# A change to a kernel

A Trainium2 kernel in raw Bass. Each change is traced through the code before it is run; then its result is given, and at the end why.

## The inputs

From the reference program:

~~~python
D_MODEL = 1024
BATCH = 1
SEQ = 256
DEPTH = 2
N_MIXERS = 2
N_SSM_LAYERS = (DEPTH + 1) // 2
N_ATTN_LAYERS = DEPTH // 2
RMS_EPS = 1e-6
SSM_GROUP = 16
SSM_GROUPS = D_MODEL // SSM_GROUP
SSM_STATE = 64
STEP_MIN = 1e-3
STEP_MAX = 1e-1
ATTN_HEAD_DIM = 64
ATTN_HEADS = D_MODEL // ATTN_HEAD_DIM
DILATED_GROUPS = ((128, 1), (512, 4), (2048, 16))
N_DIL_GROUPS = len(DILATED_GROUPS)
QKV_COLS = N_DIL_GROUPS * 3 * ATTN_HEADS * ATTN_HEAD_DIM
ATTN_BLOCK = 128
ROPE_THETA = 10000.0
PEER_HEADS = 8
PEER_N_KEYS = 128
PEER_N_EXPERTS = PEER_N_KEYS * PEER_N_KEYS
PEER_KEY_DIM = 256
PEER_HALF = PEER_KEY_DIM // 2
PEER_TOPK = 16
PEER_CHUNK = 128
kernel_name = "hybrid_s5_dilated_attn_peer"
_drawn_inputs = setup_inputs
def setup_inputs(seed: int = 0) -> dict:
    key = jax.random.key(seed)
    ks = jax.random.split(key, 20)
    f32 = jnp.float32
    nrm = jax.random.normal
    nA, nB = N_SSM_LAYERS, N_ATTN_LAYERS
    G, P, H = SSM_GROUPS, SSM_STATE, SSM_GROUP
    x = nrm(ks[0], (BATCH, SEQ, D_MODEL), f32)
    norm_mix = 1.0 + 0.02 * nrm(ks[1], (DEPTH, D_MODEL), f32)
    norm_ffn = 1.0 + 0.02 * nrm(ks[2], (DEPTH, D_MODEL), f32)
    norm_final = 1.0 + 0.02 * nrm(ks[3], (D_MODEL,), f32)
    s5_lam_re = -0.5 + 0.01 * nrm(ks[4], (nA, G, P), f32)
    s5_lam_im = jnp.pi * jnp.arange(P, dtype=f32) + 0.01 * nrm(ks[5], (nA, G, P), f32)
    s5_log_step = jax.random.uniform(ks[6], (nA, G), f32,
                                     minval=math.log(STEP_MIN), maxval=math.log(STEP_MAX))
    s5_b_re = nrm(ks[7], (nA, G, P, H), f32) * (2 * H) ** -0.5
    s5_b_im = nrm(ks[8], (nA, G, P, H), f32) * (2 * H) ** -0.5
    s5_c_re = nrm(ks[9], (nA, G, H, P), f32) * (2 * P) ** -0.5
    s5_c_im = nrm(ks[10], (nA, G, H, P), f32) * (2 * P) ** -0.5
    s5_d = nrm(ks[11], (nA, D_MODEL), f32)
    s5_w_glu = nrm(ks[12], (nA, D_MODEL, 2 * D_MODEL), f32) * D_MODEL ** -0.5
    attn_w_qkv = nrm(ks[13], (nB, D_MODEL, QKV_COLS), f32) * D_MODEL ** -0.5
    attn_w_o = nrm(ks[14], (nB, ATTN_HEADS * ATTN_HEAD_DIM, D_MODEL), f32) * (
        ATTN_HEADS * ATTN_HEAD_DIM) ** -0.5
    peer_w_q = nrm(ks[15], (DEPTH, D_MODEL, PEER_HEADS * PEER_KEY_DIM), f32) * D_MODEL ** -0.5
    peer_sub_keys = nrm(ks[16], (DEPTH, PEER_HEADS, 2, PEER_N_KEYS, PEER_HALF), f32) * PEER_HALF ** -0.5
    peer_u = nrm(ks[17], (DEPTH, PEER_N_EXPERTS, D_MODEL), f32) * D_MODEL ** -0.5
    peer_v = nrm(ks[18], (DEPTH, PEER_N_EXPERTS, D_MODEL), f32) * PEER_HEADS ** -0.5
    return {"x": x, "norm_mix": norm_mix, "norm_ffn": norm_ffn, "norm_final": norm_final,
            "s5_lam_re": s5_lam_re, "s5_lam_im": s5_lam_im, "s5_log_step": s5_log_step,
            "s5_b_re": s5_b_re, "s5_b_im": s5_b_im, "s5_c_re": s5_c_re, "s5_c_im": s5_c_im,
            "s5_d": s5_d, "s5_w_glu": s5_w_glu, "attn_w_qkv": attn_w_qkv, "attn_w_o": attn_w_o,
            "peer_w_q": peer_w_q, "peer_sub_keys": peer_sub_keys, "peer_u": peer_u,
            "peer_v": peer_v}
def setup_inputs(seed=0):
    import zlib
    import numpy as np
    out = dict(_drawn_inputs(seed))
    spreads = {}
    factors = {}
    for name, (base, spread) in spreads.items():
        noise = np.random.default_rng([zlib.crc32(name.encode()), seed]).standard_normal(out[name].shape)
        drawn = base * np.exp(spread * noise) if base else spread * noise
        out[name] = __import__('jax').numpy.asarray(drawn.astype(out[name].dtype))
    for name, factor in factors.items():
        out[name] = (out[name] * factor).astype(out[name].dtype)
    return out
~~~

## The kernel

This version passes the check below. Parts that the changes do not touch are left out, as marked.

~~~python
from collections import namedtuple
from contextlib import ExitStack
import numpy as np
import concourse.bass as bass
from concourse import mybir
F32 = mybir.dt.float32
U32 = mybir.dt.uint32
ALU = mybir.AluOpType
ACT = mybir.ActivationFunctionType
AX = mybir.AxisListType
P = 128
D = 1024
SEQ = 256
NC = SEQ // P
KT = D // P
# ... lines 16 to 22 left out
HEADS, DH = 16, 64
DILATED = ((128, 1), (512, 4), (2048, 16))
NG = len(DILATED)
PH, NKEYS, TOPK = 8, 128, 16
QUARTERS = 4
QH, QHP = PH // QUARTERS, 2 * PH // QUARTERS
# ... lines 29 to 33 left out
QUAD = 4
TG = P // QUAD
QUADS = STEPS // QUAD
QPQ = QUADS // QUARTERS
BLOCK = 512
# ... lines 39 to 52 left out
TopK = namedtuple("TopK", "stop itop itopf best pos posi posj posij posf gsum grec found gex S2 cand eq")
# ... lines 54 to 57 left out
def norm_event(layer, c, ffn):
    return 4 * layer + 2 * c + ffn
def build(nc, x, gains, lam, b_in, b_state, c_out, d_skip, w_glu, w_qkv, w_o, w_q, keys, experts, consts,
          masks, out):
    ctx = ExitStack()
    with ctx:
# ... lines 64 to 67 left out
        X = sb("X", [P, NC, D])
        H = sb("H", [P, D])
        Hrep = sb("Hrep", [P, QUAD, D])
        hT = sb("hT", [P, KT, P])
        gT = sb("gT", [P, KT, P])
        gains_at = [sb("gain_mix", [P, D]), sb("gain_ffn", [P, D])]
# ... lines 74 to 79 left out
        lay = sb("lay", [P, NC, 2, QUAD, QUADS])
# ... lines 81 to 86 left out
        S = sb("S", [P, 2, 2, TG])
        zs = sb("zs", [P, 5, PAIRS])
        conv = sb("conv", [P, KT, 32])
        stat = sb("stat", [P, 8])
# ... lines 91 to 96 left out
        ps = ctx.enter_context(nc.psum_tensor("ps", [P, 8, 512], F32))
# ... lines 98 to 131 left out
        sig = view(area, 12288, D)
        craw = view(ringmem, 0, 2, PAIRS, GH)
        small = view(ringmem, 1024, 28, PAIRS)
        tmpc = view(ringmem, 2048, 4, PAIRS, GH)
        BS = wt[:, 0, 0:4, :].rearrange("p k n -> p (k n)").rearrange(
            "p (i w c) -> p i w c", i=PAIRS, w=2)
        wq_ring = [view(ringmem, 4096 * i, KT, BLOCK) for i in (2, 3)]
        wglu = [wt[:, 1]] + [view(ringmem, 4096 * i, KT, BLOCK) for i in (1, 2, 3)]
        (lre, lim, step, xr, sn, cs, lr, li, lm1, dn, rdn, ta, tb, tc, td, cre, cim, cre2, cim2, absf,
# ... lines 141 to 146 stand in the diff
        def top_k_places(small, big):
            best, pos, posi, posj = [view(small, 192 + 32 * i, QH, TOPK) for i in range(4)]
            return TopK(stop=view(small, 0, QHP, TOPK), itop=view(small, 64, QHP, TOPK).bitcast(U32),
                        itopf=view(small, 128, QHP, TOPK), best=best, pos=pos.bitcast(U32),
                        posi=posi.bitcast(U32), posj=posj.bitcast(U32),
                        posij=view(small, 256, 2, QSTEPS).bitcast(U32),
                        posf=view(small, 320, 2 * QSTEPS), gsum=view(small, 416, QH),
                        grec=view(small, 418, QH), found=view(small, 420, 2, QSTEPS),
                        gex=view(small, 384, QH, TOPK), S2=view(big, 0, QHP, NKEYS),
# ... lines 156 to 168 left out
        QT = view(area, 9216, NG, 4, P)
# ... lines 170 to 183 left out
        h_half = sem("h_half")
# ... lines 185 to 191 left out
        gain_in = [sem("gain_mix_in"), sem("gain_ffn_in")]
# ... lines 193 to 196 left out
        glu_used = sem("glu_used")
        wq_in = [sem(f"wq_in{i}") for i in range(2)]
        wq_used = sem("wq_used")
# ... lines 200 to 203 left out
        root_ready = sem("root_ready")
        normed = sem("normed")
        turned = sem("turned")
# ... lines 207 to 241 left out
        glu_done = sem("glu_done")
# ... lines 243 to 247 left out
        gate_exp = sem("gate_exp")
# ... lines 249 to 252 left out
        hrep_ready = sem("hrep_ready")
# ... lines 254 to 280 left out
        class Gather:
            def __init__(self, slot):
                self.slot, self.done = slot, 0
            def at(self, phase, n):
                if phase is None:
                    return
                end = STEPS * phase + 2 * min(n, PAIRS_G)
                while self.done < end:
                    self.slot(self.done)
                    self.done += 1
# ... lines 291 to 295 left out
        def event(ph, i, heads=(0, QH)):
            if ph == 0 and i == 0:
                return heads[1]
            last_phase = ph == 2 * NC - 1 and (i > 0 or heads[1] > 1)
            return QUARTERS * ph + i + 2 + last_phase
        FIRST = [(0, 0, (h, h + 1)) for h in range(QH)]
        LAST = [(2 * NC - 1, 0, (h, h + 1)) for h in range(QH)]
        BANKS0 = (5, 6, 7, 4)
# ... lines 304 to 323 left out
        def _(sp):
            def load_gain(n):
                which = n % 2
                sp.dma_start(gains_at[which][:, :],
                             gains[n:n + 1, :].to_broadcast([P, D])).then_inc(gain_in[which], 16)
# ... lines 329 to 332 left out
            sp.dma_start(X[:, 0, :], x[0:P, :]).then_inc(x_in[0], 16)
# ... lines 334 to 338 left out
            def weights(layer, c, first, last):
                for i in range(first, last):
                    n = item(layer, c, i)
                    if layer == 0:
                        src = w_glu[i] if i < WQ0 else w_q[0, i - WQ0]
                    elif i < WO:
                        src = w_qkv[i]
                    elif i < WQ1:
                        src = w_o[i - WO]
                    else:
                        src = w_q[1, i - WQ1]
# ... lines 350 to 355 left out
                    sp.dma_start(wt[:, n % 2].rearrange("p k n -> p (k n)"), src).then_inc(w_in[n % 2], 16)
            def next_gain(e, n):
                sp.wait_ge(normed, e + 1)
# ... lines 359 to 365 left out
            sp.dma_start(X[:, 1, :], x[P:2 * P, :]).then_inc(x_in[1], 16)
            weights(0, 0, 5, 6)
            sp.wait_ge(glu_used, 4)
            for i in range(2):
                sp.dma_start(wq_ring[i].rearrange("p k n -> p (k n)"), w_q[0, 2 + i]).then_inc(wq_in[i], 16)
            weights(0, 1, 0, 1)
            next_gain(norm_event(0, 1, 0), 2)
            sp.wait_ge(idx_ready, event(0, QUARTERS - 1))
            weights(0, 1, 1, 8)
            next_gain(norm_event(0, 1, 1), 3)
# ... lines 376 to 383 left out
            next_gain(norm_event(1, 1, 0), 4)
            for c in range(NC):
                sp.wait_ge(out_ready, c + 1)
                sp.dma_start(out[c * P:(c + 1) * P, :], H[:, :]).then_inc(out_done, 16)
            sp.wait_ge(out_done, 16 * NC)
        @block.tensor
        def _(pe):
            def slot(s):
# ... lines 392 to 395 left out
                n, j = divmod(at, QUAD)
# ... lines 397 to 404 left out
                                         start=(n == 0), stop=(n == QUADS - 1), skip_group_check=True)
                last.then_inc(v_pe, 1)
            g = Gather(slot)
            def spread_block(phase, u, bank, behind):
                j, half = divmod(u, 2)
                rows_j = slice(TG * j, TG * (j + 1))
                if behind is not None:
# ... lines 412 to 420 stand in the diff
                    if SPREAD_TO[u] == 4:
                        pe.wait_ge(best_ready, event(phase, 0))
                    spread_block(phase, u, SPREAD_TO[u], SPREAD_BEHIND[u])
            def phase_end(phase):
                g.at(phase, PAIRS_G - 2)
                spread_next(phase + 1, (4, 5))
                g.at(phase, PAIRS_G - 1)
                spread_next(phase + 1, (6,))
                g.at(phase, PAIRS_G)
                spread_next(phase + 1, (7,))
            def turn(src, event):
                pe.wait_ge(normed, event + 1)
                for k in range(KT):
                    last = pe.transpose(ps[:, 2 + k // 4, (k % 4) * P:(k % 4 + 1) * P],
                                        src[:, k * P:(k + 1) * P], ident)
# ... lines 436 to 443 stand in the diff
                        last = pe.transpose(ps[:, 2 + half, (k % 4) * P:(k % 4 + 1) * P],
                                            src[:, k * P:(k + 1) * P], ident)
                    if half == 0:
                        last.then_inc(half_turned, 1)
                last.then_inc(turned, 1)
            def project(n, bank, act):
                pe.wait_ge(w_in[n % 2], 16 * (n // 2 + 1))
                for k in range(KT):
                    last = pe.matmul(ps[:, bank, :], act[:, k, :], wt[:, n % 2, k, :], start=(k == 0),
                                     stop=(k == KT - 1))
                last.then_inc(w_used, 1)
            def project_turned(n, bank, second_half=None, parts=(0, 1, 2, 3), done=None, w=None,
                               opens=True, ends=True):
                if w is None:
                    pe.wait_ge(w_in[n % 2], 16 * (n // 2 + 1))
                    w = wt[:, n % 2]
                for k in range(KT):
                    if k == KT // 2 and second_half is not None:
                        pe.wait_ge(hT_ready, second_half + 1)
                    for m in parts:
                        last = pe.matmul(ps[:, bank, m * P:(m + 1) * P], w[:, k, m * P:(m + 1) * P],
                                         hT[:, k, :], start=(opens and k == 0 and m == parts[0]),
                                         stop=(k == KT - 1), skip_group_check=True)
                if ends:
                    last.then_inc(done or w_used, 1)
            def peer_scores(gphase, layer, c, at_norm, at_wq):
                e, ph = norm_event(layer, c, 1), NC * layer + c
                g.at(gphase, at_norm + 2)
                turn(H, e)
# ... lines 473 to 475 left out
                for i in range(QUARTERS + 1):
# ... lines 477 to 481 left out
                    if i < QUARTERS:
                        project_turned(item(layer, c, (WQ0, WQ1)[layer] + i), 4 + i)
# ... lines 484 to 487 left out
            def last_first_scores(gphase, ph, e, at_wq):
# ... lines 489 to 491 left out
                project_turned(n, 4, parts=(0, 1), done=first_q)
# ... lines 493 to 496 left out
                project_turned(n, 5, parts=(2, 3))
# ... lines 498 to 500 left out
            def score_quarter(ph, i, heads=(0, QH)):
                pe.wait_ge(q_copied, event(ph, i, heads))
                bank = 4 + i + (heads == (1, 2))
                for m in range(2 * heads[0], 2 * heads[1]):
# ... lines 505 to 508 left out
            def last_scores():
                for i in range(1, QUARTERS):
                    n = item(1, NC - 1, WQ1 + i)
                    for half in range(2):
# ... lines 513 to 515 left out
                        project_turned(n, 4 + i, parts=(2 * half, 2 * half + 1), opens=(half == 0),
# ... lines 517 to 532 left out
            def s5_bu(c, m):
# ... lines 534 to 536 left out
                if m == ST // 2:
                    pe.wait_ge(hT_ready, norm_event(0, c, 0) + 1)
                for weights, half in ((WB, 1), (LB, 0)):
                    if c == 0 and half == 0:
                        pe.wait_ge(lb_ready, m + 1)
                    for i in range(2):
                        for r in range(2):
                            for q in range(PPT):
                                quad, at = slice(32 * q, 32 * (q + 1)), r * P + i * HALF
                                last = pe.matmul(ps[:, 4 + q, at:at + HALF],
                                                 weights[quad, 2 * m + i, r, :],
                                                 hT[quad, 2 * m + i, half * HALF:(half + 1) * HALF],
# ... lines 549 to 564 left out
            def s5_y(c, k):
# ... lines 566 to 581 left out
                for q in range(PPT):
                    quad = slice(32 * q, 32 * (q + 1))
                    last = pe.matmul(ps[quad, 2, 0:HALF], conv[quad, k, :], hT[quad, k, 0:HALF],
# ... lines 585 to 610 left out
            def first_scores():
                e = norm_event(0, 0, 1)
                turn_halves(H, e, 1)
                pe.wait_ge(half_copied, 2)
                def score(count, bank, i, parts=(0, 1, 2, 3)):
                    pe.wait_ge(q_copied, count)
                    for m in parts:
                        last = pe.matmul(ps[:, bank, m * P:(m + 1) * P], qT[:, i % 2, m, :],
                                         keysT[:, QHP * i + m, :], start=True, stop=True,
                                         skip_group_check=True)
                    last.then_inc(score_done, 1)
                project_turned(item(0, 0, WQ0), 4, e, parts=(0, 1), done=first_q)
# ... lines 623 to 641 stand in the diff
                pe.wait_ge(lamT_ready, 1)
                lam_to_channels(0)
                lam_to_channels(1)
                turn_halves(H, norm_event(0, 0, 0), 0)
                pe.wait_ge(half_copied, 1)
                pe.wait_ge(wb_in, 16)
                s5_bu(0, 0)
# ... lines 649 to 653 left out
                pe.wait_ge(hT_ready, norm_event(0, 0, 0) + 1)
# ... lines 655 to 666 left out
                    if k == KT - 2:
                        pe.wait_ge(bu_used, ST)
                        for n in range(k - 1):
                            glu_rest(n)
                glu_first(KT - 2, KT + 1)
                for n in range(KT - 3, KT - 1):
                    glu_rest(n)
# ... lines 674 to 679 stand in the diff
                pe.wait_ge(best_ready, event(0, 1))
                pe.wait_ge(score_copied, 1)
                s5_bu(c, 0)
                open_y()
                for m in range(ST):
                    g.at(gphase, S5_AT[m] + (1 if m else 2))
                    if m + 1 < ST:
# ... lines 687 to 763 left out
            def layer1(gphase, c):
                e = norm_event(1, c, 0)
                g.at(gphase, 1)
                pe.wait_ge(hrep_ready, 2 * QUAD * (gphase + 1))
                turn(H, e)
                for half in range(2):
                    base = QKV_AT[half]
                    for j in range(11):
                        g.at(gphase, base + j)
                        n = 9 * (2 * c + half) + j
                        if j < 9:
# ... lines 775 to 782 left out
                            project(item(1, c, QKV + 9 * half + j), 2 + j % 2, hT)
# ... lines 784 to 824 left out
        def _(act):
            steps = [0]
            def link(ins):
                steps[0] += 1
                ins.then_inc(act_step, 1)
                act.wait_ge(act_step, steps[0])
            def slot(s):
# ... lines 832 to 835 left out
                n, j = divmod(at, QUAD)
# ... lines 837 to 842 left out
                for i in range(2):
                    last = act.activation(S[:, u % 2, i, :], own, ACT.Copy,
                                          scale=lay[:, phase % NC, 1, j - 1 + i, n:n + 1])
# ... lines 846 to 848 left out
                if beside_heads(phase, at // 2):
                    link(act.activation(tanhs[:, b, :], gelu_args[:, b, :], ACT.Tanh))
                    for i in range(2):
                        half = halves[:, b, i:i + 1]
                        last = act.activation(gelus[:, b, i:i + 1], tanhs[:, b, i:i + 1], ACT.Identity,
                                              bias=half, scale=half)
# ... lines 855 to 859 left out
                act.wait_ge(gelu_ready, u + 1)
                for i in range(2):
                    last = act.activation(S[:, u % 2, i, :], S[:, u % 2, i, :], ACT.Copy,
                                          scale=gelus[:, u % 2, i:i + 1])
                last.then_inc(s_ready, 1)
            g = Gather(slot)
            def copy_block(phase, u, bank):
# ... lines 867 to 874 stand in the diff
                    copy_block(phase, u, SPREAD_TO[u])
            def phase_end(phase):
                g.at(phase, PAIRS_G)
                act.wait_ge(dots_ready, PAIRS_G * (phase + 1))
                copy_next(phase + 1, (4, 5, 6))
                g.at(phase + 1, 1)
                copy_next(phase + 1, (7,))
            def root(e):
                act.wait_ge(var_ready, e + 1)
                act.activation(stat[:, 2:3], stat[:, 1:2], ACT.Sqrt).then_inc(root_ready, 1)
            def copy_turn(dst, src_ready, count, done):
                act.wait_ge(src_ready, count)
                act.copy(dst[:, :, :].rearrange("p k t -> p (k t)"), banks(2, 4)).then_inc(done, 1)
            def copy_half(half, event, use):
                if half == 0:
                    act.wait_ge(half_turned, use + 1)
                else:
                    act.wait_ge(turned, event + 1)
                dst, src = hT[:, 4 * half:4 * half + 4, :], ps[:, 2 + half, :]
                if use == 0:
                    last = by_parity(dst, src)
                else:
                    last = act.copy(dst.rearrange("p k t -> p (k t)"), src)
                last.then_inc((half_copied, hT_ready)[half], 1)
            def by_parity(dst, src):
                return act.copy(dst.rearrange("p k (b a) -> p k b a", b=2),
                                src.rearrange("p (k a b) -> p k b a", a=HALF, b=2))
            def peer_scores(gphase, layer, c, at_norm, at_wq):
                e, ph = norm_event(layer, c, 1), NC * layer + c
# ... lines 904 to 906 left out
                copy_turn(hT, turned, e + 1, hT_ready)
# ... lines 908 to 916 left out
                gate_quarter(ph, 0)
            def last_first_gates(gphase, ph, at_wq):
# ... lines 919 to 927 left out
                for h in range(QH):
                    g.at(gphase, HEAD_GATE[h])
                    gate_quarter(*LAST[h])
            def copy_query(ph, i, n):
                act.wait_ge(w_used, n + 1)
                if i >= 2:
                    act.wait_ge(score_done, event(ph, i - 2))
                act.copy(qT[:, i % 2].rearrange("p k t -> p (k t)"),
                         ps[:, 4 + i, :]).then_inc(q_copied, 1)
# ... lines 937 to 944 stand in the diff
                n, at = QPQ * i + QPQ // QH * heads[0], TOPK * heads[0]
                act.wait_ge(sel_ready, e)
                for j in range(QUAD):
                    for r in range(QUAD):
                        last = act.copy(lay[TG * r:TG * (r + 1), ph % NC, :, j, n:n + width],
                                        sel[TG * j:TG * (j + 1), :, at + width * r:at + width * (r + 1)])
                    if e == 1:
                        link(last)
                        act.copy(rows[:, 0, j, 0:width],
                                 lay[:, 0, 0, j, 0:width]).then_inc((first_rows, idx_ready)[j == QUAD - 1], 1)
                if e == 1:
                    return
                link(last)
                act.copy(rows[:, ph % NC, :, n:n + width],
                         lay[:, ph % NC, 0, :, n:n + width]).then_inc(idx_ready, 1)
            def last_gates():
                ph = 2 * NC - 1
                for n in range(PAIRS_G):
                    g.at(ph, n)
                    for i in range(1, QUARTERS):
                        if n == LATE_AT[i][1] + 1:
                            copy_query(ph, i, item(1, NC - 1, WQ1 + i))
                        if n == LAST_PARTS[TOPK_PARTS * i + TOPK_PARTS - 1]:
                            gate_quarter(ph, i)
# ... lines 969 to 975 left out
            def table(m):
# ... lines 977 to 982 left out
                act.activation(cosT[:, q, :], cosT[:, q, :], ACT.Sin, bias=half_pi[:, 0:1], scale=-TWO_PI)
                act.activation(sinT[:, q, :], sinT[:, q, :], ACT.Sin, scale=TWO_PI).then_inc(tab_act, 1)
            def place_c(n):
                act.wait_ge(c_ready, n + 1)
                for a in range(2):
                    half = slice(STATE * a, STATE * (a + 1))
                    act.activation((CW, CL)[n // 2][half, :, n % 2, GH * a:GH * (a + 1)], tmpc[half, n],
                                   ACT.Copy, scale=(1.0, -1.0)[n % 2]).then_inc(cw_ready, 1)
            def base_y(c, k):
                act.activation(ps[:, 2, 0:P], hT[:, k, :], ACT.Copy,
                               scale=skip[:, k:k + 1]).then_inc(y_base, 1)
# ... lines 994 to 1011 left out
            def first_layer0():
# ... lines 1013 to 1034 left out
                for half in range(2):
                    act.wait_ge(glu_used, 2 * half + 1)
                    act.activation(sig[:, half * BLOCK:(half + 1) * BLOCK], ps[:, half, :],
                                   ACT.Sigmoid).then_inc(sig_ready, 1)
                e = norm_event(0, 0, 1)
                root(e)
                copy_half(0, e, 1)
                copy_half(1, e, 1)
                root(norm_event(0, 1, 0))
                def copy_q(i, bank, parts=slice(0, QHP)):
                    act.copy(qT[:, i % 2, parts].rearrange("p k t -> p (k t)"),
                             ps[:, bank, P * parts.start:P * parts.stop]).then_inc(q_copied, 1)
# ... lines 1047 to 1063 stand in the diff
                copy_q(1, BANKS0[1])
                for i in range(2):
                    last = act.copy(late_scores[i].rearrange("p a n -> p (a n)"), ps[:, BANKS0[2 + i], :])
                last.then_inc(score_copied, 1)
                g.at(0, PARTS0_AT[0])
                act.wait_ge(turned, norm_event(0, 1, 0) + 1)
                for half in range(2):
                    last = by_parity(hT[:, 4 * half:4 * half + 4, :], ps[:, 2 + half, :])
                last.then_inc(hT_ready, 1)
                g.at(0, PARTS0_AT[3])
                gate_quarter(0, 1, apart=(0, PARTS0_AT[3] + 1))
            def layer0(gphase, c):
                e = norm_event(0, c, 0)
                link(act.activation(MS[:, :, 0:1], ramp[:, 0:PPD].unsqueeze(2), ACT.Copy, scale=0.0))
# ... lines 1078 to 1081 left out
                for z in (P3, P4):
                    act.activation(z[:, :, 0:1], ramp[:, 0:PPD].unsqueeze(2), ACT.Copy, scale=0.0)
                open_states(0)
                base_y(c, 0)
                for n in range(S5_AT[0] + 1, S5_AT[ST] + 1):
                    g.at(gphase, n)
                    if n in PARTS0_AT[7::4]:
                        gate_quarter(0, PARTS0_AT.index(n) // TOPK_PARTS + 1, apart=(0, n + 1))
# ... lines 1090 to 1099 left out
                act.activation(sig, banks(6, 8), ACT.Sigmoid).then_inc(sig_ready, 1)
                peer_scores(gphase, 0, c, NORM1_AT, WQ_AT)
            def exp_p(c, half, h):
                u, n = HEADS * c + NH * half + h, NG * P * (c + 1)
                act.wait_ge(nmx_ready, u + 1)
                act.activation(SS[u % 2][:, 0:n], SS[u % 2][:, 0:n], ACT.Exp, bias=nmx[:, u:u + 1],
                               scale=DH ** -0.5, accum_out=den[:, u:u + 1]).then_inc(p_ready, 1)
# ... lines 1107 to 1112 left out
            def layer1(gphase, c):
                e = norm_event(1, c, 0)
                g.at(gphase, 2)
                copy_turn(hT, turned, e + 1, hT_ready)
                for half in range(2):
                    base = QKV_AT[half]
                    for j in range(9 + 3):
                        g.at(gphase, base + j)
                        if half == 0 and base + j in PARTS_AT[3::4]:
                            gate_quarter(c + 1, PARTS_AT.index(base + j) // TOPK_PARTS + 1,
                                         apart=(gphase, base + j + 1))
                        if j >= 1 and j <= 9 and (j - 1) % 3 == 2:
                            act.wait_ge(w_used, item(1, c, QKV + 9 * half + j))
                            gr = (j - 1) // 3
                            dst = V0[:, gr, half * BLOCK:(half + 1) * BLOCK] if c == 0 else V1[:, gr, :]
                            act.copy(dst, ps[:, 2 + (j - 1) % 2, :]).then_inc(acc_v, 1)
                        if j >= 3 and (j - 3) % 3 < 2:
# ... lines 1130 to 1132 left out
                            dst = (QT[:, gr] if k == 0 else
                                   K0[:, gr, 4 * half:4 * half + 4, :] if c == 0 else K1[:, gr])
                            act.copy(dst.rearrange("p m t -> p (m t)"), ps[:, 4 + m % 2, :]).then_inc(qk_copied, 1)
                    base = HEADS_AT + HALF_AT * half
                    if half == 0:
                        g.at(gphase, PARTS_AT[-1])
                        gate_quarter(c + 1, QUARTERS - 1, apart=(gphase, PARTS_AT[-1] + 1))
# ... lines 1140 to 1149 left out
            act.activation(step, small[:, 2, :], ACT.Exp).then_inc(lam_act, 1)
            act.wait_ge(lam_dve, 1)
            act.activation(mag1, xr, ACT.Exp)
            act.activation(mag, xr, ACT.Exp, scale=2.0).then_inc(lam_act, 1)
            act.wait_ge(lam_dve, 2)
            act.activation(sn, frac1, ACT.Sin, scale=TWO_PI).then_inc(lam_act, 1)
            act.wait_ge(zeroed, 6)
            link(act.activation(absf, frac1, ACT.Abs))
            act.activation(cs, absf, ACT.Sin, bias=half_pi[:, 0:1], scale=-TWO_PI).then_inc(lam_act, 1)
# ... lines 1159 to 1164 left out
            root(norm_event(1, 0, 0))
            layer1(1, 0)
            phase_end(1)
            root(norm_event(1, 1, 0))
# ... lines 1169 to 1174 left out
        def _(pool):
# ... lines 1176 to 1182 left out
            def link(ins):
                steps[0] += 1
                ins.then_inc(pool_step, 1)
                pool.wait_ge(pool_step, steps[0])
# ... lines 1187 to 1196 left out
            def c_plane(n):
# ... lines 1198 to 1200 left out
                first, second, op = ((re, im, ALU.subtract), (im, re, ALU.add))[n % 2]
# ... lines 1202 to 1221 left out
            for s in range(2 * NC * STEPS):
                phase, at = divmod(s, STEPS)
                n, j = divmod(at, QUAD)
                if s < QUAD - 1:
                    pool.wait_ge(first_rows, s + 1)
                if at % QSTEPS == (QUAD - 1 if s < QUAD else 0):
# ... lines 1228 to 1230 left out
                if s in (4, 6):
                    pool.wait_ge(wq_used, s // 2 - 1)
# ... lines 1233 to 1239 left out
        def _(v):
            steps = [0]
            def link(ins):
                steps[0] += 1
                ins.then_inc(dve, 1)
                v.wait_ge(dve, steps[0])
            def slot(s):
                u, second = divmod(s, 2)
                phase, at = divmod(s, STEPS)
                n, j = divmod(at, QUAD)
# ... lines 1250 to 1255 left out
                if n == 0:
                    v.wait_ge(hrep_ready, 2 * QUAD * phase + 2 * j + 2)
                v.wait_ge(landed[i], 16 * (s // RING + 1))
                last = v.tensor_tensor_reduce(ring[:, i, 0:D], ring[:, i, 0:D], hrep(phase, j),
                                              1.0, 0.0, ALU.mult, ALU.add, dots[:, b, second:second + 1])
                if not second:
                    return
                if beside_heads(phase, at // 2):
# ... lines 1264 to 1267 left out
                    link(v.tensor_scalar(arg, arg, GELU_X3, GELU_X, ALU.mult, ALU.add))
# ... lines 1269 to 1271 left out
            def peer_end(phase):
# ... lines 1273 to 1277 left out
                v.tensor_tensor(X[:, c, :], X[:, c, :], banks(0, 2), ALU.add).then_inc(peer_done, 1)
            def norm_sum(c):
                link(v.tensor_tensor_reduce(gflat, X[:, c, :], X[:, c, :], 1.0, 0.0, ALU.mult,
                                            ALU.add, stat[:, 0:1]))
                v.tensor_scalar(stat[:, 1:2], stat[:, 0:1], 1.0 / D, EPS, ALU.mult,
                                ALU.add).then_inc(var_ready, 1)
            def norm_scale(c, e, done, h_free, count):
                which = e % 2 if e < 8 else 0
                v.wait_ge(root_ready, e + 1)
                link(v.reciprocal(stat[:, 3:4], stat[:, 2:3]))
                v.wait_ge(gain_in[which], 16 * (min(e, 8) // 4 + 1))
                if count:
                    v.wait_ge(h_free, count)
                v.scalar_tensor_tensor(out=H[:, :], in0=X[:, c, :], scalar=stat[:, 3:4],
                                       in1=gains_at[which][:, :], op0=ALU.mult, op1=ALU.mult).then_inc(done, 1)
            def norm(gphase, start, c, e, done, h_free, count):
                norm_sum(c)
                g.at(gphase, start + 1)
                norm_scale(c, e, done, h_free, count)
            def norm_halves(c, e, between=None):
                link(v.tensor_tensor_reduce(gflat, X[:, c, :], X[:, c, :], 1.0, 0.0, ALU.mult,
                                            ALU.add, stat[:, 0:1]))
                v.tensor_scalar(stat[:, 1:2], stat[:, 0:1], 1.0 / D, EPS, ALU.mult,
                                ALU.add).then_inc(var_ready, 1)
                if between is not None:
                    between()
                v.wait_ge(root_ready, e + 1)
                link(v.reciprocal(stat[:, 3:4], stat[:, 2:3]))
                v.wait_ge(gain_in[e % 2], 16)
                for half in range(2):
                    cols = slice(half * 512, (half + 1) * 512)
                    v.scalar_tensor_tensor(out=H[:, cols], in0=X[:, c, cols], scalar=stat[:, 3:4],
                                           in1=gains_at[e % 2][:, cols], op0=ALU.mult,
                                           op1=ALU.mult).then_inc((h_half, normed)[half], 1)
            def s5_lambda():
# ... lines 1313 to 1318 left out
                link(v.tensor_scalar(whole2, turns2, ROUND, -ROUND, ALU.add, ALU.add))
                v.tensor_tensor(fracs, turns2, whole2, ALU.subtract).then_inc(lam_dve, 1)
                v.wait_ge(lam_dve, 2)
            def s5_tables():
# ... lines 1323 to 1326 left out
                link(v.tensor_scalar(cosT[:, q, :], sinT[:, q, :], ROUND, -ROUND, ALU.add, ALU.add))
# ... lines 1328 to 1333 left out
            def whole_turns(m):
                q = slice(PPT * m, PPT * (m + 1))
                v.wait_ge(x_ready, m)
                v.tensor_scalar(cosT[:, q, :], sinT[:, q, :], ROUND, -ROUND, ALU.add,
                                ALU.add).then_inc(whole_ready, 1)
            def s5_norms():
                v.tensor_tensor(ta, lre, lre, ALU.mult)
                link(v.tensor_tensor(tb, lim, lim, ALU.mult))
                link(v.tensor_tensor(dn, ta, tb, ALU.add))
                v.reciprocal(rdn, dn)
            def s5_coef():
                s5_norms()
                v.wait_ge(step_ready, 1)
                link(v.tensor_scalar(lm1, lr, -1.0, None, ALU.add))
# ... lines 1348 to 1351 left out
                v.tensor_tensor(cre, ta, tb, ALU.add)
# ... lines 1353 to 1361 left out
                v.tensor_tensor(cim2, tc, td, ALU.add).then_inc(coef_ready, 1)
            def s5_lb(m):
# ... lines 1364 to 1374 left out
                v.tensor_tensor(l_im, l_im, LC, ALU.add).then_inc(lb_ready, 1)
# ... lines 1376 to 1378 left out
            def s5_rotate(c, m):
# ... lines 1380 to 1388 left out
                link(v.tensor_tensor(T1, T1, T2, ALU.add))
# ... lines 1390 to 1392 left out
                for src, zm in ((T1, zmre), (T2, zmim)):
                    first = by_pair(src)[:, :, 0:1]
                    last = v.tensor_tensor(first, first, zm[:, PPD * m:PPD * (m + 1)].unsqueeze(2), ALU.add)
                link(last)
            def s5_scan(c, m):
# ... lines 1398 to 1402 left out
                link(v.tensor_tensor_scan(flat[3], flat[0], flat[1], 0.0, ALU.mult, ALU.add))
                v.tensor_tensor_scan(flat[4], flat[0], flat[2], 0.0, ALU.mult, ALU.add).then_inc(scanned, 1)
# ... lines 1405 to 1413 left out
            def first_rotate(m):
# ... lines 1415 to 1425 left out
                v.tensor_tensor(T1, T1, T2, ALU.add)
                link(v.tensor_tensor(T4, T4, T3, ALU.subtract))
            def first_scan(m):
                v.wait_ge(mg_ready, m + 1)
                for src, dst, ready in ((T1, ZR, zr_ready), (T4, ZI, zi_ready)):
                    v.tensor_tensor_scan(dst.rearrange("p q t -> p (q t)"),
                                         MG[m % 2].rearrange("p q t -> p (q t)"),
                                         src.rearrange("p q t -> p (q t)"), 0.0,
                                         ALU.mult, ALU.add).then_inc(ready, 1)
# ... lines 1435 to 1445 left out
                v.tensor_tensor(SI[:, :, 1:HALF + 1], by_pair(Q2), by_pair(T3), ALU.add).then_inc(prod_ready, 1)
            def first_layer0():
# ... lines 1448 to 1457 left out
                        first_rotate(m + 1)
                for half in range(2):
                    cols = slice(half * BLOCK, (half + 1) * BLOCK)
                    v.wait_ge(sig_ready, half + 1)
                    v.wait_ge(glu_used, 2 + 2 * half)
                    if half == 0:
                        link(v.tensor_tensor(sig[:, cols], sig[:, cols], ps[:, 3, :], ALU.mult))
# ... lines 1465 to 1476 stand in the diff
                    g.at(gphase, n)
                    if n in PARTS0_AT:
                        i, part = divmod(PARTS0_AT.index(n), TOPK_PARTS)
                        top_k_part(0, i + 1, part)
                    if n == S5_AT[0]:
                        v.wait_ge(z0_ready, ST)
                        v.tensor_tensor(zmre, z0re, mag, ALU.mult)
# ... lines 1484 to 1486 left out
                    if n - 1 in S5_AT[1:ST]:
                        s5_scan(c, S5_AT.index(n - 1))
                    if n == S5_AT[0] + 1:
                        s5_rotate(c, 0)
                    if n in S5_AT[1:ST]:
                        s5_rotate(c, S5_AT.index(n))
                g.at(gphase, GLU_AT + 5)
# ... lines 1494 to 1500 stand in the diff
                for part in range(TOPK_PARTS):
                    g.at(gphase, start + part)
                    top_k_part(ph, i, part, heads)
            def top_k_part(ph, i, part, heads=(0, QH)):
                (best_of_halves, sum_pairs, best_of_sums, find_experts)[part](ph, i, heads)
            def best_of_halves(ph, i, heads):
# ... lines 1507 to 1510 left out
                else:
                    bank = 4 + i + (heads == (1, 2)) if ph else 4 if heads == (0, 1) else BANKS0[i]
# ... lines 1513 to 1515 left out
                v.wait_ge(score_done, event(ph, i, heads) if ph or i == 0 else event(0, QUARTERS - 1))
                halves = range(2 * heads[0], 2 * heads[1])
# ... lines 1518 to 1524 left out
            def sum_pairs(ph, i, heads):
                w = top_k_at(ph, i)
                halves = range(2 * heads[0], 2 * heads[1])
# ... lines 1528 to 1533 left out
                hs = slice(*heads)
                ms = slice(2 * heads[0], 2 * heads[1])
                pairs = w.stop.rearrange("p (h two) k -> p h two k", two=2)
                v.tensor_copy(w.itopf[:, ms], w.itop[:, ms])
                shape = [P, heads[1] - heads[0], TOPK, TOPK]
                link(v.tensor_tensor(w.cand.rearrange("p h (i j) -> p h i j", j=TOPK)[:, hs],
                                     spread(pairs[:, hs, 0, :], 3, shape),
                                     spread(pairs[:, hs, 1, :], 2, shape), ALU.add))
            def best_of_sums(ph, i, heads):
                w = top_k_at(ph, i)
                cand2 = w.S2.rearrange("p (h two) n -> p h (two n)", two=2)
                hs = slice(*heads)
                for h in range(*heads):
                    last = v.max(w.best[:, h, 0:8], w.cand[:, h, :])
                link(last)
                for h in range(*heads):
# ... lines 1550 to 1552 left out
                for h in range(*heads):
                    last = v.max(w.best[:, h, 8:16], cand2[:, h, :])
                link(last)
                v.tensor_tensor(w.gex[:, hs], w.best[:, hs],
                                w.best[:, hs, 0:1].to_broadcast([P, heads[1] - heads[0], TOPK]),
                                ALU.subtract).then_inc(best_ready, 1)
                for h in range(*heads):
                    last = v.max_index(w.pos[:, h, 8:16], w.best[:, h, 8:16], cand2[:, h, :])
                link(last)
            def find_experts(ph, i, heads):
                w = top_k_at(ph, i)
                e, nh = event(ph, i, heads), heads[1] - heads[0]
                ihalves = w.itopf.rearrange("p (h two) k -> p h two k", two=2)
                hs, steps = slice(*heads), slice(TOPK * heads[0], TOPK * heads[1])
# ... lines 1567 to 1580 left out
                link(v.tensor_reduce(w.found[:, :, steps], eq, AX.X, ALU.add))
                if e > 1:
                    v.wait_ge(idx_ready, e - 1)
                v.scalar_tensor_tensor(out=sel[:, 0, steps], in0=w.found[:, 0, steps], scalar=float(NKEYS),
                                       in1=w.found[:, 1, steps], op0=ALU.mult, op1=ALU.add)
                v.wait_ge(gate_exp, e)
                link(v.tensor_reduce(w.gsum[:, hs], w.gex[:, hs], AX.X, ALU.add))
                link(v.reciprocal(w.grec[:, hs], w.gsum[:, hs]))
                v.tensor_tensor(sel[:, 1, steps].rearrange("p (h k) -> p h k", h=nh), w.gex[:, hs],
# ... lines 1590 to 1595 left out
            def rope(c, half, j):
# ... lines 1597 to 1613 left out
                v.tensor_tensor(rr[:, :, hi], ra[:, :, hi], rb[:, :, lo], ALU.add).then_inc(roped, 1)
            def attn_mask(c, half, h):
# ... lines 1616 to 1620 left out
                v.tensor_tensor_reduce(SS[u % 2][:, 0:n], banks(2, 5)[:, at:at + n], mask[:, 0:n],
                                       1.0, NEG, ALU.add, ALU.max, mx[:, u:u + 1]).then_inc(s_masked, 1)
# ... lines 1623 to 1625 left out
            def attn_scale(c, half):
# ... lines 1627 to 1629 left out
                link(v.reciprocal(rden[:, u:u + NH], den[:, u:u + NH]))
# ... lines 1631 to 1633 left out
            def layer1(gphase, c):
                norm(gphase, 0, c, norm_event(1, c, 0), normed, h_spread, 2 * QUAD * (2 + c))
# ... lines 1636 to 1655 left out
                v.tensor_tensor(X[:, c, :], X[:, c, :], banks(4, 6), ALU.add).then_inc(wo_done, 1)
                v.wait_ge(wo_done, c + 1)
                norm(gphase, WO_AT + 3, c, norm_event(1, c, 1), normed, None, 0)
# ... lines 1659 to 1663 left out
                        g.at(gphase, HEAD_PARTS[h][part])
                        top_k_part(LAST[h][0], 0, part, LAST[h][2])
            s5_lambda()
            s5_tables()
            s5_step()
            whole_turns(1)
            v.wait_ge(x_in[0], 16)
# ... lines 1671 to 1676 stand in the diff
            v.wait_ge(peer_done, 1)
            layer1(1, 0)
            peer_end(1)
            v.wait_ge(peer_done, 2)
            layer1(2, 1)
            peer_end(2)
            v.wait_ge(peer_done, 3)
            other_quarters(3)
            norm(3, LAST_NORM, 0, 8, out_ready, h_spread, 2 * QUAD * 4)
# ... lines 1686 to 1688 left out
def _constants():
# ... lines 1690 to 1693 left out
    con[:, C_REP:C_REP + P] = np.tile(np.eye(TG), (QUAD, QUAD))
# ... lines 1695 to 1758 left out
~~~

## The check

Each version is built for the chip and then run in the instruction-level simulator with its race detector on. The run must end, and the outputs must be finite and agree with the reference within bounds. A version can fail by a data race, a semaphore race, a deadlock, NaN or inf, wrong values, a read of memory that it has not written, or a refusal by the build. The simulator fills memory that was never written with NaN and refuses most reads of bytes that still belong to an earlier tile.

## Change 1, to the kernel above

~~~diff
--- before.py
+++ after.py
@@ -141,6 +141,7 @@
          mag1) = [small[:, i, :] for i in (0, 1) + tuple(range(3, 22))]
         turns2, whole2, fracs = [small[:, i:i + 2, :] for i in (22, 24, 26)]
         frac1, frac = fracs[:, 0, :], fracs[:, 1, :]
+        root0 = stat[:, 4:5]
         gflat = gT[:, :, :].rearrange("p k t -> p (k t)")
         qT = view(area, 14336, 2, QHP, P)
         qs = sb("qs", [P, 512])
@@ -412,9 +413,9 @@
                     pe.wait_ge(hrep_ready, 2 * QUAD * phase + behind + 1)
                 pe.matmul(ps[:, bank, :], rep[rows_j, :], H[rows_j, half * 512:(half + 1) * 512],
                           start=True, stop=True, skip_group_check=True).then_inc(h_spread, 1)
-            def spread_first():
+            def spread_first(blocks):
                 pe.wait_ge(normed, norm_event(0, 0, 1) + 1)
-                for u in range(2 * QUAD):
+                for u in blocks:
                     spread_block(0, u, u % 4, u - 4 if u >= 4 else None)
             def spread_next(phase, blocks):
                 for u in blocks:
@@ -436,8 +437,8 @@
                 last.then_inc(turned, 1)
             def turn_halves(src, event, use):
                 for half in range(2):
-                    if half == 0:
-                        pe.wait_ge(h_half, use + 1)
+                    if half == 0 or use:
+                        pe.wait_ge(h_half, use + half + 1)
                     else:
                         pe.wait_ge(normed, event + 1)
                     for k in range(4 * half, 4 * half + 4):
@@ -623,19 +624,22 @@
                 pe.wait_ge(keys_in, 16)
                 score(1, 4, 0, (0, 1))
                 pe.wait_ge(con_in, 16)
-                spread_first()
+                spread_first(range(QUAD))
+                def ring_block(i):
+                    pe.wait_ge(wq_in[i - 2], 16)
+                    project_turned(None, BANKS0[i], done=wq_used, w=wq_ring[i - 2])
+                ring_block(2)
+                spread_first(range(QUAD, 2 * QUAD))
                 project_turned(item(0, 0, WQ0), BANKS0[0], parts=(2, 3))
                 score(2, BANKS0[0], 0, (2, 3))
+                g.at(0, 1)
                 pe.wait_ge(best_ready, 1)
-                for i in (2, 3):
-                    pe.wait_ge(wq_in[i - 2], 16)
-                    project_turned(None, BANKS0[i], done=wq_used, w=wq_ring[i - 2])
-                g.at(0, 1)
+                ring_block(3)
+                g.at(0, 2)
                 score(3, BANKS0[2], 2)
                 score(4, BANKS0[3], 3)
-                g.at(0, 2)
+                g.at(0, 3)
                 project_turned(item(0, 0, WQ0 + 1), BANKS0[1])
-                g.at(0, 3)
                 score(5, BANKS0[1], 1)
             def first_layer0():
                 lam_rows()
@@ -674,6 +678,7 @@
                 glu_first(KT - 1, KT + 1)
                 first_scores()
             def layer0(gphase, c):
+                pe.wait_ge(hrep_ready, 2 * QUAD)
                 turn(H, norm_event(0, c, 0))
                 g.at(gphase, S5_AT[0])
                 pe.wait_ge(hT_ready, norm_event(0, c, 0) + 1)
@@ -867,8 +872,8 @@
                 j, half = divmod(u, 2)
                 act.wait_ge(h_spread, 2 * QUAD * phase + u + 1)
                 act.copy(hrep(phase, j)[:, half * 512:(half + 1) * 512], ps[:, bank, :]).then_inc(hrep_ready, 1)
-            def spread_h():
-                for u in range(2 * QUAD):
+            def spread_h(blocks):
+                for u in blocks:
                     copy_block(0, u, u % 4)
             def copy_next(phase, blocks):
                 for u in blocks:
@@ -937,8 +942,8 @@
             def gate_quarter(ph, i, heads=(0, QH), apart=None):
                 e, gex = event(ph, i, heads), top_k_at(ph, i).gex
                 act.wait_ge(best_ready, e)
-                act.activation(gex[:, heads[0]:heads[1]], gex[:, heads[0]:heads[1]],
-                               ACT.Exp).then_inc(gate_exp, 1)
+                act.activation(gex[:, heads[0]:heads[1]], gex[:, heads[0]:heads[1]], ACT.Exp,
+                               scale=root0 if ph == 0 else 1.0).then_inc(gate_exp, 1)
                 if apart:
                     g.at(*apart)
                 width = QPQ // QH * (heads[1] - heads[0])
@@ -1047,17 +1052,18 @@
                 act.wait_ge(first_q, 1)
                 copy_q(0, 4, slice(0, 2))
                 act.wait_ge(z0_ready, ST)
-                spread_h()
+                spread_h(range(QUAD))
                 gate_quarter(*FIRST[0])
+                spread_h(range(QUAD, 2 * QUAD))
                 act.wait_ge(w_used, item(0, 0, WQ0) + 1)
                 copy_q(0, BANKS0[0], slice(2, 4))
-                gate_quarter(*FIRST[1])
-                act.wait_ge(wq_used, 1)
+                g.at(0, 1)
                 act.wait_ge(score_done, 2)
                 copy_q(2, BANKS0[2])
-                g.at(0, 1)
+                g.at(0, 2)
                 act.wait_ge(wq_used, 2)
                 copy_q(3, BANKS0[3])
+                gate_quarter(*FIRST[1])
                 g.at(0, 3)
                 act.wait_ge(w_used, item(0, 0, WQ0 + 1) + 1)
                 act.wait_ge(score_done, 4)
@@ -1465,12 +1471,19 @@
                     else:
                         v.tensor_tensor(sig[:, BLOCK:896], sig[:, BLOCK:896], ps[:, 2, P:512], ALU.mult)
                         link(v.tensor_tensor(sig[:, 896:D], sig[:, 896:D], ps[:, 4, 0:P], ALU.mult))
-                    last = v.tensor_tensor(X[:, 0, cols], X[:, 0, cols], sig[:, cols], ALU.add)
-                last.then_inc(glu_done, 1)
-                v.wait_ge(glu_done, 1)
-                norm_halves(0, norm_event(0, 0, 1))
+                    v.tensor_tensor(X[:, 0, cols], X[:, 0, cols], sig[:, cols], ALU.add).then_inc(glu_done, 1)
+                    if half == 0:
+                        v.wait_ge(gain_in[1], 16)
+                    v.wait_ge(glu_done, half + 1)
+                    v.tensor_tensor(H[:, cols], X[:, 0, cols], gains_at[1][:, cols], ALU.mult).then_inc(h_half, 1)
+                e = norm_event(0, 0, 1)
+                norm_sum(0)
+                v.wait_ge(root_ready, e + 1)
+                link(v.reciprocal(root0, stat[:, 2:3]))
                 v.wait_ge(x_in[1], 16)
                 norm_sum(1)
+                v.wait_ge(turned, e + 1)
+                v.tensor_scalar(H[:, :], H[:, :], root0, None, ALU.mult).then_inc(normed, 1)
                 top_k(None, 0, *FIRST[0])
             def layer0(gphase, c):
                 for n in range(PARTS0_AT[0], S5_AT[ST] + 1):
@@ -1494,7 +1507,7 @@
                 v.wait_ge(sig_ready, 3)
                 link(v.tensor_tensor(sig, sig, banks(4, 6), ALU.mult))
                 v.tensor_tensor(X[:, c, :], X[:, c, :], sig, ALU.add).then_inc(glu_done, 1)
-                v.wait_ge(glu_done, c + 1)
+                v.wait_ge(glu_done, c + 2)
                 norm(gphase, NORM1_AT, c, norm_event(0, c, 1), normed, None, 0)
                 top_k(gphase, WQ_AT + 2, c, 0)
             def top_k(gphase, start, ph, i, heads=(0, QH)):
@@ -1671,6 +1684,7 @@
             norm_halves(0, 0, lambda: whole_turns(2))
             first_layer0()
             norm_scale(1, norm_event(0, 1, 0), normed, h_spread, 2 * QUAD)
+            g.at(0, 2)
             top_k(None, 0, *FIRST[1])
             layer0(0, 1)
             peer_end(0)
~~~

### Trace

1. The diff, hunk by hunk.
- `root0 = stat[:, 4:5]`: a new name on a spare column of `stat`, [128, 1] fp32.
- `spread_first(blocks)`: the PE spread is split. Banks `u % 4`, semaphores `h_spread` and `hrep_ready`.
- `turn_halves`: for `use` = 1 both halves now wait on `h_half` (2, then 3), not on `normed`. It writes banks 2 and 3.
- `first_scores`: `ring_block(2)` (bank 7) moves up between the spreads. `ring_block(3)` (bank 4) comes after `g.at(0, 1)` and `best_ready` 1.
- PE `layer0`: adds a wait on `hrep_ready` 8.
- `spread_h(blocks)`: the matching split on ACT.
- `gate_quarter`: the Exp takes `scale=root0` when `ph == 0`.
- `first_layer0` on ACT: gates and query copies are reordered, and the wait on `wq_used` 1 is dropped.
- `first_layer0` on DVE: `glu_done` and `h_half` now rise once per half, `H` holds X times gain, `root0` is computed, and `H` is scaled in place with `normed`.
- DVE `layer0`: waits on `glu_done` `c + 2`.
- Main DVE stream: adds `g.at(0, 2)` before `top_k(None, 0, *FIRST[1])`.

2. Arithmetic. The queries of phase 0 come from unscaled `H`, so every score of a token is larger by its rms. The factor is positive per partition, so the order of the top 16 holds. `gex` is a difference of sums of scores, and `Exp` with `scale=root0` restores the factor. The gates of quarters 1 to 3 also have `ph == 0`, and their queries use the same `hT`. The experts' dots use `hrep`, copied from `H` after `tensor_scalar(H, H, root0)`. The values agree if the order of accesses holds.

3. `root0` and `stat`. `norm_sum(0)` raises `var_ready` to 2 and ACT's `root(1)` writes `stat[:, 2:3]`. DVE waits `root_ready` 2 and links the reciprocal. Only then does `norm_sum(1)` raise `var_ready` to 3 and allow the next root. The Exp reads `root0` after `best_ready`, which DVE raises later than the link. ScalarE takes a [P, 1] scale. No printed line writes column 4 otherwise; parts of the file are left out.

4. Counts. `h_half`: `norm_halves(0, 0, ...)` gives 1 and the two new products give 2 and 3; `turn_halves(H, e, 1)` waits 2 and 3. `normed`: 1 from event 0, and 2 from the `tensor_scalar`, which `spread_first` awaits. `glu_done`: 1 and 2 in `first_layer0`, then 3 in `layer0(0, 1)`, whose wait is `c + 2` = 3. All of these match.

5. In-place scaling of `H`. Could it meet the transposes that read `H`? DVE waits `turned` 2, raised by the last transpose of half 1, and the Trainium skill's TensorE page says matmuls complete in program order. So all eight reads are done first. `gains_at[1]` is waited for with `gain_in[1]` 16.

6. Which PSUM banks does the earlier `h_half` open? Formerly `norm_halves(0, norm_event(0, 0, 1))` began after both halves of the GLU and after `glu_done`, so `h_half` 2 meant that every GLU read of PSUM was over. Now the DVE loop runs as follows.
 - half 0: wait `sig_ready` 1 and `glu_used` 2. Multiply by `ps[:, 3, :]`, add into X, wait `glu_done` 1, write `H[:, 0:512]`, raise `h_half` to 2.
 - half 1: wait `sig_ready` 2 and `glu_used` 4. Then `v.tensor_tensor(sig[:, BLOCK:896], sig[:, BLOCK:896], ps[:, 2, P:512], ALU.mult)`, then a read of `ps[:, 4, 0:P]`, and later `h_half` 3.
 The read of bank 2, columns 128 to 511, comes after the increment that makes `h_half` 2.

7. The PE side. The end of its `first_layer0` is `glu_first(KT - 1, KT + 1)` and `first_scores()`, which begins with `turn_halves(H, e, 1)`. For half 0 the wait is `pe.wait_ge(h_half, use + half + 1)`, value 2. Then k = 0..3 run `pe.transpose(ps[:, 2 + half, (k % 4) * P:(k % 4 + 1) * P], ...)`: bank 2, columns 0:128, 128:256, 256:384, 384:512. Transposes k = 1, 2, 3 overwrite exactly the GLU columns that DVE's half 1 has still to read.

 Does another wait order them? `glu_used` 4 orders PE before DVE, not DVE before PE. `sig_ready` concerns ACT. `glu_done` is not waited for on PE between the GLU and the transposes, since that call and all of `turn_halves` are printed. PE's next wait that implies the half-1 read is `h_half` 3, after the four bank-2 transposes. Nothing closes this one. It is an unordered PE write against a DVE read of one bank in all quadrants, which the PSUM page calls a collision; even when the two do not overlap, the linear part is lost if PE goes first. Bank 3 is safe: its read ends before `h_half` 2.

8. The dropped `wq_used` 1. `copy_q(2, BANKS0[2])` reads bank 7 after `score_done` 2. `ring_block(2)` stands before `score(2, ...)` on PE, and completion is in order, so bank 7 is finished. `qT[:, 0]` is free too, because scores 1 and 2 have read it.

9. Cycle check. PE spreads 0..3 and ACT copies them. FIRST[0] needs `score_done` 1. PE's blocks 4..7 wait `hrep_ready` 1..4. DVE's `norm_scale` needs `h_spread` 8, available. DVE pairs 0 and 1 need `hrep_ready` up to 8 and rows 0..3, which need only FIRST[0]'s gate. ACT does pair 0, `copy_q(2)`, pair 1, waits `wq_used` 2, then runs FIRST[1]'s gate. PE reaches `ring_block(3)` after pair 0 and `best_ready` 1. Pool waits `wq_used` 1 at slot 4 and 2 at slot 6; neither is needed before PE raises it. No printed cycle appears. The inner waits of the slots are left out.

10. PSUM for the rest. `ring_block(3)` writes bank 4 after `best_ready` 1, past FIRST[0]'s score reads. PE's slots reach banks 0 and 1 after ACT's pair 0, itself behind `spread_h(range(QUAD, 2 * QUAD))`; the slot's own wait is not printed. The added `hrep_ready` 8 guards banks 2 and 3 for `turn`.

11. Weighing. Counts, scaling and the new interleaving hold in the printed lines. The early `h_half` lets PE transpose into bank 2 while DVE's second GLU half still has to read it. No schedule contains an ordering between the two, so the race detector should report PE's write against DVE's read. Wrong values would follow from the same fault but rank behind it. The forecast is a data race in PSUM bank 2.

Verdict before the run: it fails with a data race (chance of passing: 4 in 100).

### Result

The version failed with a data race.

~~~text
PsumBankConflict: PSUM bank conflict (core 0): PE WRITE(ps) and the earlier DVE READ(ps) both use PSUM bank 2, partitions 0-31, and nothing orders them: the earlier instruction is DVE instruction #123 and engine PE is only synchronized with DVE instructions through #122.
Prior Instruction I-10041 : DVE TensorTensor wait:S[glu_used]>=4 out=[dt.float32@area_set+12800:[[15904, 128], [1, 384]]] in=[dt.float32@area_set+12800:[[15904, 128], [1, 384]], dt.float32@ps_set+1152:[[4096, 128], [1, 384]]] op=AluOpType.mult 
Current Instruction I-736 :  PE Matmult wait:S[h_half]>=2 out=[dt.float32@ps_set+1024:[[4096, 128], [1, 128]]] in=[dt.float32@con_set:[[656, 128], [1, 128]], dt.float32@H_set:[[1024, 128], [1, 128]]] start_tensor_calc=True stop_tensor_calc=True is_transpose=True tile_size=(128, 128) tile_position=(0, 0) 
~~~

## Trying a fix

Steps 6 and 7 found it: the DVE READ, #123, is the `ps[:, 2, P:512]` product; the PE WRITE waits only `S[h_half]>=2`, hence #122. Half 0 should use bank 3, already read by then, and half 1 bank 2, behind `h_half` 3.

~~~diff
--- before.py
+++ after.py
@@ -443,5 +443,5 @@
                         pe.wait_ge(normed, event + 1)
                     for k in range(4 * half, 4 * half + 4):
-                        last = pe.transpose(ps[:, 2 + half, (k % 4) * P:(k % 4 + 1) * P],
+                        last = pe.transpose(ps[:, 2 + (half ^ use), (k % 4) * P:(k % 4 + 1) * P],
                                             src[:, k * P:(k + 1) * P], ident)
                     if half == 0:
@@ -896,5 +896,5 @@
                 else:
                     act.wait_ge(turned, event + 1)
-                dst, src = hT[:, 4 * half:4 * half + 4, :], ps[:, 2 + half, :]
+                dst, src = hT[:, 4 * half:4 * half + 4, :], ps[:, 2 + (half ^ use), :]
                 if use == 0:
                     last = by_parity(dst, src)
~~~

For `use` 1, PE fills bank 3 after `h_half` 2 and bank 2 after `h_half` 3; `copy_half` reads the same banks. `use` 0 is unchanged. Bank 4 is also safe, since `project_turned` follows the wait for 3. No count changes, so no new cycle appears. The remaining risk is a fault hidden behind the first stop: the left-out inner waits of the slots, or a left-out wait on `glu_done`. That risk is moderate. Chance of passing: 82 in 100.

The patched version passed the check.

The run confirms that the pair in bank 2 was the only fault that the check reports; the patched version was not run on a chip. The patch cures it: each half now transposes into a bank already read before the increment it waits for. It adds no wait and gives up no part of the change. The two edits were tested only together. The left-out waits named in the forecast raised no fault in this run.

## Why change 1 failed

The rule comes from the message and the Trainium skill's PSUM page: two engines must be kept apart per bank and quadrant, not per address. The named accesses touch disjoint columns of one bank, and that is already a conflict.

Before the change, `norm_halves(0, norm_event(0, 0, 1))` started after `v.wait_ge(glu_done, 1)`, so the increment that PE awaits came after every GLU read of PSUM by DVE.

On a chip (not run) the PSUM page gives `PSUM_COLLISION` and wrong data if the accesses overlap in time, and GLU columns are lost if PE goes first.

The trace in hindsight. The forecast was right. Steps 6 and 7 decided it, and both hold. Recounted, the `h_half` values 2 and 3, `glu_done` 1, 2, 3, `turned` 2, the banks 7 and 4 of `ring_block`, and the column ranges all match the code.

Steps 3, 9 and 10 rested partly on left-out lines: other uses of `stat` column 4 and the inner waits of the slots. The patched version keeps the `root0` scaling, the split spreads, the new interleaving and the dropped `wq_used` wait, so its pass settles those doubts for the simulator. The trace named no second fault, and the run showed none.

To carry over. When a semaphore is raised earlier, per half instead of after the whole, list the PSUM banks and quadrants that its waiter uses after the wait. Check that the other engines' earlier accesses to them are ordered before that use, by that increment or by another wait. Compare by bank and quadrant, not by column.
